# A change to a kernel

A Trainium2 kernel in raw Bass. Each change is traced through the code before it is run; then its result is given, and at the end why.

## The inputs

From the reference program:

~~~python
D_MODEL = 2048
BATCH = 1
SEQ = 512
DEPTH = 1
PLE_DIM = 256
ATT_HEADS = 16
ATT_HD = 64
ATT_W = ATT_HEADS * ATT_HD
ROT_DIM = ATT_HD // 4
ROPE_THETA = 500000.0
DILATION_CFG = ((128, 1), (512, 4), (2048, 16))
HG_HEADS = 8
HG_DK = 128
HG_DV = 128
HG_W = HG_HEADS * HG_DV
HG_F = HG_HEADS * HG_DK
HG_CHUNK = 64
MIX_W = ATT_W + HG_W
SPLITS = (ATT_W, ATT_W, ATT_W, ATT_W,
          HG_F, HG_F, HG_F, HG_W, HG_W)
IN_W = sum(SPLITS)
SPLIT_IDX = [int(i) for i in np.cumsum(SPLITS)[:-1]]
EPS = 1e-6
NEG = -1e30
DEPTH_2 = 2
HEAD_DIM = 128
RET_HEADS = 6
RET_W = RET_HEADS * HEAD_DIM
RET_CHUNK = 128
DIFF_HEADS = 4
DIFF_QK = HEAD_DIM // 2
DIFF_W = DIFF_HEADS * HEAD_DIM
Q_BLOCK = 128
LRU_W = 768
LRU_BLOCKS = 8
LRU_BW = LRU_W // LRU_BLOCKS
CONV_W = 4
LRU_C = 8.0
D_MIX = RET_W + DIFF_W + LRU_W
SPLIT_SIZES = (RET_W, RET_W, RET_W, RET_W,
               DIFF_W, DIFF_W, DIFF_W, DIFF_W,
               LRU_W, LRU_W)
D_IN = sum(SPLIT_SIZES)
def setup_inputs(seed=0):
    out = dict(first_inputs(seed))
    for name, value in second_inputs(seed + 1).items():
        if name != "x":
            out[name + "_2"] = value
    return out
def setup_inputs(seed=0):
    import zlib
    import numpy as np
    out = dict(_drawn_inputs(seed))
    spreads = {}
    factors = {'lb_fwd': 8.0,
     'lb_bwd': 8.0,
     'diff_lambda_k1_2': 2.853,
     'diff_subln_g_2': 3.597,
     'lru_ba_2': 64.0,
     'lru_bx_2': 63.673,
     'lru_conv_b_2': 3.939}
    for name, (base, spread) in spreads.items():
        noise = np.random.default_rng([zlib.crc32(name.encode()), seed]).standard_normal(out[name].shape)
        drawn = base * np.exp(spread * noise) if base else spread * noise
        out[name] = __import__('jax').numpy.asarray(drawn.astype(out[name].dtype))
    for name, factor in factors.items():
        out[name] = (out[name] * factor).astype(out[name].dtype)
    return out
~~~

## The kernel

This version passes the check below. Parts that the changes do not touch are left out, as marked.

~~~python
from contextlib import ExitStack
import numpy as np
import concourse.bass as bass
from concourse import mybir
F32 = mybir.dt.float32
F32R = mybir.dt.float32r
U8 = mybir.dt.uint8
I32 = mybir.dt.int32
ACT = mybir.ActivationFunctionType
ALU = mybir.AluOpType
AX = mybir.AxisListType
P = 128
S = 512
D = 2048
KT = D // P
EPS = 1e-6
NEG = -1e30
ROWS = 36
E_ROW = 16
PRIMED = 1
# ... lines 21 to 28 left out
LAYERS = 2
RET_HEADS, DIF_HEADS, LRU_TILES = 6, 4, 6
LRU_BW = 96
T_PP, T_HGG, T_HG, T_ATT, T_OUT, T_PG, T_L2 = 0, 2, 10, 42, 74, 90, 106
R_LX, R_RET, R_DIF, R_LG, R_OUT, PER_LAYER = 0, 6, 30, 46, 52, 68
NT = T_L2 + LAYERS * PER_LAYER
G_PRE, G_POST, G_PLE, G_HG, LBF, LBB = 0, 16, 32, 48, 49, 65
PAR1 = 81
G2_PRE, G2_POST, G2_SUB, CONV_W, CONV_B, BA, BX, LAM = 0, 16, 32, 33, 57, 63, 69, 75
# ... lines 38 to 53 left out
class Tile:
    def __init__(self, c, *terms):
        self.c, self.terms = c, terms
    def plus(self, n):
        return Tile(self.c + n, *self.terms)
    def times(self, k, add=0):
        v = self.c * k + add
        for m, i in self.terms:
            v = i * (m * k) + v
        return v
    def pair(self):
        v = self.c // 2
        for m, i in self.terms:
            v = i * (m // 2) + v
        return v
    @property
    def odd(self):
        return self.c % 2
def build(nc, wt, xT, pT, pos1, pos2, par1, par2, dlam, gw, cst, idn, masks, bias, dec, cmask, out):
    ctx = ExitStack()
    with ctx:
        sems = {}
        def sb(name, shape, dt=F32):
            return ctx.enter_context(nc.sbuf_tensor(name, shape, dt))
        def sem(name):
            if name not in sems:
                sems[name] = ctx.enter_context(nc.semaphore(name))
            return sems[name]
# ... lines 82 to 84 left out
        WH = sb("w_high", [P, KT, P], F32R)
# ... lines 86 to 89 left out
        W = sb("work", [P, ROWS, S])
# ... lines 91 to 93 left out
        ONES = sb("ones", [P, P])
        IDN = sb("identity", [P, P])
        PR1 = sb("params_1", [P, PAR1])
        PR2 = sb("params_2", [P, LAYERS, PAR2])
# ... lines 98 to 100 left out
        SM = sb("small", [P, 64])
        PRIME = sb("prime", [1, len(REUSE_SIGNALS) + 1])
        Z = [ctx.enter_context(nc.psum_tensor(f"z{i}", [P, S], F32)) for i in range(2)]
        SC = [ctx.enter_context(nc.psum_tensor(f"scores{i}", [P, S], F32)) for i in range(2)]
        TP = [ctx.enter_context(nc.psum_tensor(f"turned{i}", [P, S], F32)) for i in range(2)]
        OB = ctx.enter_context(nc.psum_tensor("o_bank", [P, S], F32))
        def row(r, n=1):
            return W[:, r, :] if n == 1 else W[:, r:r + n, :]
# ... lines 109 to 111 left out
        H = 0
        E = E_ROW
        SQ0, SQ1, ACC, RSTD = 32, 33, 34, 35
# ... lines 115 to 117 left out
        QT, KTR, VTA, QN, KN, RW, TM = 22, 23, 24, 25, 26, 27, 28
        CT1, ST1, BIAS = 29, 30, 31
        SMR, PRB, VN, PT = 0, 2, 4, 5
        CTR, STR, CTD, STD, CM, DEC = 29, 30, 31, 32, 33, 34
# ... lines 122 to 124 left out
        GW, XC = 9, 16
        SPARE = {2: SC[0], 3: SC[1]}
        PG_BANK = {2: SC[0], 3: SC[1]}
        LX_BANK = {2: SC[0], 3: SC[1], 4: TP[0], 5: TP[1]}
# ... lines 129 to 131 left out
        PH, PL = UL[:, 12:14, :], UL[:, 14:16, :]
        ROOT = TP[1]
# ... lines 134 to 136 left out
        def _(sp):
            def load(t):
                sp.dma_start(RAW[:, t.odd, :], wt[t.times(1)]).then_inc(sem("w_raw1" if t.odd else "w_raw0"), 16)
            load(Tile(0))
            load(Tile(1))
            with sp.Fori(1, NT // 2) as g:
                for o in range(2):
                    t = Tile(o, (2, g))
                    sp.wait_ge(sem("l_ready"), t.times(4, -4))
# ... lines 146 to 149 left out
        def _(pool):
# ... lines 151 to 153 left out
            def low_parts(t):
                for q in range(4):
                    pool.wait_ge(sem("h_ready"), t.times(4, q + 1))
                    pool.tensor_tensor(
                        WL[:, 4 * q:4 * q + 4, :], RAW[:, t.odd, 512 * q:512 * q + 512].rearrange("p (k c) -> p k c", k=4),
                        WH[:, 4 * q:4 * q + 4, :].bitcast(F32), ALU.subtract).then_inc(sem("l_ready"), 1)
            def low_parts_apart(t, x):
                for q in range(4):
                    pool.wait_ge(sem("h_ready"), t.times(4, q + 1))
                    pool.tensor_tensor(
                        four(XLO[x] + q), RAW[:, t.odd, 512 * q:512 * q + 512].rearrange("p (k c) -> p k c", k=4),
                        four(XHI[x] + q).bitcast(F32), ALU.subtract).then_inc(sem("l_ready"), 1)
            def add_residual(tiles):
                pool.wait_ge(sem("x0_loaded"), 16)
                pool.wait_ge(sem("h_loaded"), LAYERS * 64 + 64)
                with pool.Fori(0, tiles // 2) as i:
                    for s in range(2):
                        pool.wait_ge(sem("tile_scaled"), i * 2 + s + 1)
                        m = i * 2 + s
                        pool.tensor_tensor(W[:, m, :], W[:, m, :], MIX[:, m, :], ALU.add).then_inc(sem("h_new"), 1)
# ... lines 174 to 184 left out
        def _(pe):
            def quarter(t, q, gen=None, spare=None, behind=2):
                bank = Z[t.odd] if spare is None else spare
                if q == 0 and spare is None:
                    if t.c in (T_HGG, T_HGG + 1) and not t.terms:
                        pe.wait_ge(sem("e_out"), 16)
                    else:
                        pe.wait_ge(sem("z_free"), t.times(1, 1 - T_HGG - behind))
                pe.wait_ge(sem("l_ready"), t.times(4, q + 1))
# ... lines 194 to 199 left out
                mm.then_inc(sem("w_free"), 1)
            def three_tiles(t, gen):
                pe.wait_ge(sem("z_free"), t.times(1, -T_HGG))
                for q in range(4):
                    pe.wait_ge(sem("l_ready"), t.times(4, 8 + q + 1))
                    for k in range(4 * q, 4 * q + 4):
# ... lines 206 to 209 left out
                        for x, bank in enumerate((Z[0], Z[1], SC[0])):
                            for n, (w, u) in enumerate(((hi, UH), (hi, UL), (lo, UH))):
                                mm = pe.matmul(bank[:], w[x], u[:, k, :], start=(k == 0 and n == 0),
                                               stop=(k == KT - 1 and n == 2))
                    mm.then_inc(sem("w_free"), 3)
# ... lines 215 to 220 stand in the diff
                    mm = pe.transpose(TP[0][:, c * P:(c + 1) * P], src[:, c * P:(c + 1) * P], IDN[:])
                mm.then_inc(sem(done), 1)
            def hg_work(j, p):
                def level(n):
# ... lines 225 to 231 left out
                    if n <= 8:
                        bank = SC[n % 2]
# ... lines 234 to 249 left out
                    else:
                        pe.wait_ge(sem("hvn_ready"), j + 1)
                        pe.wait_ge(sem("hro_ready"), PRIMED + j)
                        for c in range(4):
                            bank = TP[c // 2]
# ... lines 255 to 268 left out
                if p == 14:
                    sum_rows(row(HSQ), TP[1], (sem("hsq_ready"), j + 1), "hss_done")
# ... lines 271 to 304 left out
            def ret_work(j, p, b):
                if p == 1:
                    pe.wait_ge(sem("gate_read"), PRIMED + j * 2)
                if p == 0:
                    turn_v(row(VTA), (sem("rqt_ready"), j + 1), "rv_turned")
# ... lines 310 to 322 left out
                if p == 8:
                    sum_rows(row(NRO), TP[1], (sem("rsq_ready"), j + 1), "rss_done")
# ... lines 325 to 332 left out
            def dif_work(j, p):
# ... lines 334 to 362 left out
                if p == 15:
                    sum_rows(row(NRO), TP[1], (sem("dsq_ready"), j + 1), "dss_done")
            WORK = {"hg": hg_work, "att": att_work, "ret": ret_work, "dif": dif_work}
            def step(t, work=None, j=None, between={}, behind=(2, 2, 2, 2), **kw):
                for p in range(16):
                    s, q = divmod(p, 4)
                    if t is not None:
                        quarter(t.plus(s), q, behind=behind[s])
                    if work is not None:
                        WORK[work](j, p, **kw)
                    if p in between:
                        between[p]()
# ... lines 375 to 386 left out
                    pe.wait_ge(sem("l_ready"), 4 * t + n // 2 + 1)
# ... lines 388 to 393 left out
                mm.then_inc(sem("w_free") if n % 2 else sem("e_even"), 1)
            for m in range(8):
                for q in range(4):
                    quarter(Tile(T_HGG + m), q, 0 if m == 0 else None, SPARE.get(m), 4 if m in (4, 5) else 2)
                if m == 2:
                    pe.wait_ge(sem("consts"), 16)
                    pe.wait_ge(sem("ones_set"), 1)
                    sum_rows(row(ACC), OB, (sem("sq_used"), PRIMED + 16), "ss_done")
            step(Tile(T_HG))
            with pe.Fori(1, HG_HEADS) as i:
                step(Tile(T_HG, (4, i)), work="hg", j=i - 1)
            step(Tile(T_ATT), work="hg", j=HG_HEADS - 1)
            pe.wait_ge(sem("hg_done"), PRIMED + HG_HEADS)
            with pe.Fori(1, PAIRS) as i:
# ... lines 408 to 414 stand in the diff
                    quarter(Tile(T_PG + m), q, None, PG_BANK.get(m), 4)
            with pe.Fori(3, KT // 2) as i:
# ... lines 417 to 423 stand in the diff
                    for q in range(4):
                        quarter(Tile(T_L2 + R_LX + m, (PER_LAYER, l)), q, None, LX_BANK[m])
                        if m == 4 and q == 1:
                            sum_rows(row(ACC), OB, (sem("sq_used"), PRIMED + l * 32 + 64), "ss_done")
                step(Tile(T_L2 + R_RET, (PER_LAYER, l)), behind=(6, 6, 2, 2))
# ... lines 429 to 436 left out
                with pe.Fori(1, DIF_HEADS) as i:
                    step(Tile(T_L2 + R_DIF, (PER_LAYER, l), (4, i)),
                         work="dif", j=l * DIF_HEADS + i - 1)
                step(Tile(T_L2 + R_LG, (PER_LAYER, l)), work="dif", j=l * DIF_HEADS + DIF_HEADS - 1)
                for m in range(4, LRU_TILES):
# ... lines 442 to 448 stand in the diff
                n = t.plus(1)
                act.wait_ge(sem("w_raw1" if n.odd else "w_raw0"), n.pair() * 16 + 16)
                act.wait_ge(sem("w_free"), t.times(4, q + 1) if taken is None else taken)
                act.activation(WH[:, 4 * q:4 * q + 4, :],
                               RAW[:, n.odd, 512 * q:512 * q + 512].rearrange("p (k c) -> p k c", k=4),
                               ACT.Copy).then_inc(sem("h_ready"), 1)
            def high_apart(t, q, x):
                act.wait_ge(sem("w_raw1" if t.odd else "w_raw0"), t.pair() * 16 + 16)
                act.activation(four(XHI[x] + q),
                               RAW[:, t.odd, 512 * q:512 * q + 512].rearrange("p (k c) -> p k c", k=4),
                               ACT.Copy).then_inc(sem("h_ready"), 1)
            def copy(dst, src, done=None, **kw):
                i = act.activation(dst, src, ACT.Copy, **kw)
                if done:
                    i.then_inc(sem(done), 1)
            def inv_root(bank, dst, width, wait, done, out=None):
                act.wait_ge(*wait)
                act.activation(dst, bank[:], ACT.Ln, bias=CS[:, C_EPS:C_EPS + 1], scale=1.0 / width)
                act.drain()
                act.activation(dst if out is None else out, dst, ACT.Exp, scale=-0.5).then_inc(sem(done), 1)
            def gate_exp(t, src=RW, dst=TM, done="gexp"):
                act.wait_ge(sem("z_free"), t.times(1, -T_HGG + 1))
                act.activation(row(dst), row(src), ACT.Exp, scale=-1.0).then_inc(sem(done), 1)
            def gate_sigmoid(n):
# ... lines 473 to 477 left out
                act.activation(row(TM), row(TM), ACT.Exp, scale=-1.0).then_inc(sem("gexp"), 1)
            def hg_work(j, p):
# ... lines 480 to 500 left out
                if p == 13:
                    act.wait_ge(sem("hav_done"), PRIMED + j + 1)
                    act.activation(row(HSQ), OB[:], ACT.Square).then_inc(sem("hsq_ready"), 1)
                if p == 14:
                    act.wait_ge(sem("hg_done"), PRIMED + j)
                    inv_root(TP[1], row(HRO), P, (sem("hss_done"), j + 1), "hro_ready")
# ... lines 507 to 524 left out
            def ret_work(j, p, load=None, b=None, cl=None):
                if p == 9:
                    if cl is not None:
                        act.wait_ge(sem("cl_ready"), cl)
                    for g in range(2):
                        act.wait_ge(sem("gate_done"), j * 2 + g + 1)
                        act.wait_ge(sem("scan_done"), PRIMED + j)
                        act.activation(row(LR + g), SC[g][:], ACT.Exp, bias=SM[:, 32 + 6 * g + b:33 + 6 * g + b],
                                       scale=-1.0).then_inc(sem("gate_read"), 1)
                if p == 10:
                    act.wait_ge(sem("r_ready"), j + 1)
                    act.activation(row(LA), row(LR), ACT.Exp, scale=SM[:, 44 + b:45 + b]).then_inc(sem("a_ready"), 1)
                    act.activation(MIX[:, 10 + b, :], row(LR), ACT.Exp, scale=SM[:, 50 + b:51 + b]).then_inc(sem("a_ready"), 1)
                if p == 13:
# ... lines 539 to 541 left out
                    act.activation(MIX[:, 10 + b, :], MIX[:, 10 + b, :], ACT.Exp, scale=0.5).then_inc(sem("mult_ready"), 1)
# ... lines 543 to 549 left out
                if p == 6:
                    act.wait_ge(sem("ret_done"), PRIMED + j)
                    act.wait_ge(sem("rav_done"), PRIMED + j + 1)
                    act.activation(row(NRO), OB[:], ACT.Square).then_inc(sem("rsq_ready"), 1)
                if p == 8:
                    inv_root(TP[1], row(NRO), P, (sem("rss_done"), j + 1), "rro_ready")
            def dif_work(j, p):
# ... lines 557 to 560 left out
                if p in DIF_SOFTMAX:
                    a = DIF_SOFTMAX[p]
                    w = (a + 1) * P
                    for hd in range(2):
# ... lines 565 to 567 left out
                        act.activation(row(PRB + hd)[:, 0:w], row(SMR + hd)[:, 0:w], ACT.Exp, bias=SM[:, hd:hd + 1],
                                       scale=-1.0, accum_out=SM[:, 2 + hd:3 + hd]).then_inc(sem("dexp_done"), 1)
# ... lines 570 to 575 left out
                if p == 15:
                    act.wait_ge(sem("dif_done"), PRIMED + j)
                    act.wait_ge(sem("dav_done"), PRIMED + j * 4 + 4)
                    act.activation(row(NRO), OB[:], ACT.Square).then_inc(sem("dsq_ready"), 1)
                    inv_root(TP[1], row(NRO), P, (sem("dss_done"), j + 1), "dro_ready")
            WORK = {"hg": hg_work, "att": att_work, "ret": ret_work, "dif": dif_work}
            def step(t, gate=None, gates=None, hg=False, work=None, j=None, between={}, **kw):
                for p in range(16):
                    s, q = divmod(p, 4)
                    if t is not None:
                        high(t.plus(s), q)
                    if p in between:
                        between[p]()
                    if hg and p in (3, 7, 11):
                        gate_exp(t.plus(s), SG, SE, "sg_exp")
                    if work is not None:
                        WORK[work](j, p, **kw)
                    if gate is not None and p == 15:
# ... lines 594 to 600 stand in the diff
                        act.wait_ge(*late)
                    with act.Fori(a, b) as m:
                        if new is not None:
                            act.wait_ge(sem("h_new"), m + 1 + new)
                        if scale is None:
                            act.activation(UH[:, m, :], src[:, m, :], ACT.Copy).then_inc(sem("uh_ready"), 1)
                        else:
                            act.activation(UH[:, m, :], src[:, m, :], ACT.Copy,
                                           scale=scale[:, bass.ds(m, 1)]).then_inc(sem("uh_ready"), 1)
                    if weights:
# ... lines 611 to 627 stand in the diff
                    copy(MIX[:, m, :], Z[s][:], "z_free", scale=gain[:, bass.ds(m, 1)])
                for s in range(2):
                    one(t.plus(s), s, s, n, s == 0)
                    if loads:
                        loads[s]()
# ... lines 633 to 649 stand in the diff
                                  ).then_inc(sem(done), 16)
            act.dma_start(MIX[:, 14:16, :], pT.rearrange("k p t -> p k t")).then_inc(sem("p_loaded"), 16)
            act.dma_start(PR1[:], par1).then_inc(sem("cs_loaded"), 16)
            act.dma_start(CS[:], cst).then_inc(sem("cs_loaded"), 16)
            for g in range(4):
                act.dma_start(W[:, H + 4 * g:H + 4 * g + 4, :], xT[4 * g:4 * g + 4].rearrange("m p t -> p m t")
# ... lines 656 to 663 left out
                               ACT.Copy).then_inc(sem("h_ready"), 1)
# ... lines 665 to 674 left out
                    act.wait_ge(sem("w_free"), m // 2 + 1)
# ... lines 676 to 680 left out
            for l in range(LAYERS):
                act.dma_start(PR2[:, l, :], par2[l]).then_inc(sem("par_loaded"), 16)
# ... lines 683 to 685 left out
            act.dma_start(e_dram.rearrange("m p t -> p m t"), W[:, E:E + 16, :]).then_inc(sem("e_stored"), 16)
# ... lines 687 to 693 left out
            inv_root(OB, row(RSTD), D, (sem("ss_done"), 1), "rstd_ready")
# ... lines 695 to 723 left out
            act.dma_start(W[:, BIAS:BIAS + 4, :], bias).then_inc(sem("tab1_loaded"), 16)
# ... lines 725 to 730 left out
            def finished_tile(p):
                if p == 0:
                    act.wait_ge(sem("w_free"), 4 * T_OUT)
# ... lines 734 to 740 left out
            for q in (2, 3):
                high(Tile(T_OUT), q)
            def layer_params(l):
                for n in range(2):
                    act.wait_ge(sem("lam_dot"), l + 1)
                    act.activation(SM[:, 10 + n:11 + n], SM[:, 8 + n:9 + n], ACT.Exp).then_inc(sem("lam_exp"), 1)
# ... lines 747 to 759 stand in the diff
                act.activation(row(SQ0 + s), (Z[s] if bank is None else bank)[:], ACT.Exp, scale=-1.0).then_inc(sem("z_free"), 1)
            def pg_square(m, s, cnt):
                act.wait_ge(sem("pg_prod"), cnt)
# ... lines 763 to 771 stand in the diff
            pg_evict(Tile(T_PG), 0, 32)
            pg_evict(Tile(T_PG + 1), 1, 32)
            pg_square(0, 0, 1)
            pg_evict(Tile(T_PG + 2), 0, 33, PG_BANK[2])
            pg_slot(Tile(T_PG + 3), 3, 1, ((1, 1, 2), (2, 0, 3)), PG_BANK[3])
            with act.Fori(2, KT // 2 - 1) as i:
# ... lines 778 to 804 stand in the diff
                act.dma_start(row(CTD), tabs[4]).then_inc(sem("tab2_loaded"), 16)
                for m in range(3, LRU_TILES):
# ... lines 807 to 813 stand in the diff
                act.dma_start(row(DEC), dec[0]).then_inc(sem("dec_loaded"), 16)
                act.dma_start(W[:, GW:GW + 7, :], gw[l].rearrange("p (r t) -> p r t", r=7)).then_inc(sem("gw_loaded"), 16)
                step(Tile(T_L2 + R_RET, (PER_LAYER, l)), gate=l * 16 + 16)
                for h in range(1, RET_HEADS + 1):
                    step(Tile(T_L2 + R_RET + 4 * h, (PER_LAYER, l)), gate=l * 16 + (16 + h), work="ret", j=l * RET_HEADS + h - 1,
                         load=h if h < RET_HEADS else None, b=h - 1, cl=l + 1 if h == 1 else None)
                act.wait_ge(sem("ret_done"), PRIMED + l * RET_HEADS + RET_HEADS)
                act.wait_ge(sem("scan_done"), PRIMED + l * LRU_TILES + LRU_TILES)
# ... lines 822 to 825 left out
                for m in range(4, LRU_TILES):
                    t = Tile(T_L2 + R_LG + m, (PER_LAYER, l))
                    for q in range(4):
                        high(t, q)
                    gate_sigmoid(l * 16 + 26 + m)
                    if m == 4:
                        act.wait_ge(sem("dif_done"), PRIMED + l * DIF_HEADS + DIF_HEADS)
                        act.wait_ge(sem("h_stored"), l * 64 + 64)
                        load_h(out, "h_loaded")
                act.wait_ge(sem("lru_done"), l * 6 + 5)
# ... lines 836 to 842 stand in the diff
                                      ("h_new", n + POOL_LAST, 8, POOL_LAST), ("h_last", 6, 14, 16)):
                act.wait_ge(sem(name), count)
                act.dma_start(out[a:b].rearrange("m p t -> p m t"), W[:, H + a:H + b, :]).then_inc(sem("h_stored"), 16)
            act.wait_ge(sem("h_stored"), LAYERS * 64 + 96)
        @block.vector
        def _(v):
# ... lines 849 to 852 left out
            def rstd_mul(t, dst, bank=None, taken=None):
                v.drain()
                v.wait_ge(sem("w_free"), t.times(4, 4) if taken is None else taken)
                v.tensor_tensor(dst, (Z[t.odd] if bank is None else bank)[:], row(RSTD), ALU.mult).then_inc(sem("z_free"), 1)
# ... lines 857 to 870 left out
            def rotated(t, dst, cos, sin, half, scale):
                z = Z[t.odd]
                v.drain()
                v.wait_ge(sem("w_free"), t.times(4, 4))
                v.scalar_tensor_tensor(out=row(dst), in0=z[:], scalar=scale, in1=row(cos), op0=ALU.mult, op1=ALU.mult)
                for o in range(0, P, half):
                    first = (o // half) % 2 == 0
# ... lines 878 to 883 left out
            def take_heads(done):
                v.drain()
                v.tensor_copy(row(QT), row(QN))
                v.tensor_copy(row(KTR), row(KN)).then_inc(sem(done), 1)
            def hg_prepare(j):
# ... lines 889 to 898 left out
                v.tensor_tensor(row(KS), row(KF), row(KB), ALU.add).then_inc(sem("qk_ready"), 1)
# ... lines 900 to 933 left out
            def att_work(j, p):
# ... lines 935 to 954 left out
                if p == 15:
                    v.wait_ge(sem("av_done"), PRIMED + j * 4 + 4)
                    v.tensor_tensor(MIX[:, j + 8, :], OB[:], MIX[:, j + 8, :], ALU.mult).then_inc(sem("att_done"), 1)
            def lru_work(j, p, b):
# ... lines 959 to 981 left out
                if p == 14:
# ... lines 983 to 985 left out
                    v.tensor_tensor_scan(M2, row(LA), I_, 0.0, ALU.mult, ALU.add).then_inc(sem("scan_done"), 1)
# ... lines 987 to 1000 left out
            def dif_work(j, p, m=None):
                if p in DIF_SCORES:
                    a = DIF_SCORES[p]
                    w = (a + 1) * P
                    for hd in range(2):
                        wait_apart("ds_done", j * 8 + 2 * a + hd + 1)
                        v.tensor_tensor_reduce(row(SMR + hd)[:, 0:w], SC[hd][:, 0:w], row(CM)[:, S - w:S], -1.0, 3.0e38,
                                               ALU.add, ALU.min, SM[:, hd:hd + 1]).then_inc(sem("dsm_done"), 1)
                if p in DIF_SOFTMAX:
# ... lines 1010 to 1017 left out
                    v.scalar_tensor_tensor(out=row(PRB)[:, 0:w], in0=row(PRB + 1)[:, 0:w], scalar=SM[:, 6:7],
                                           in1=row(PRB)[:, 0:w], op0=ALU.mult, op1=ALU.add).then_inc(sem("dp_ready"), 1)
# ... lines 1020 to 1026 left out
            def step(t, rot=None, scales=None, gate=None, hg=None, work=None, j=None, lru=None, take=None, between={}, **kw):
                for p in range(16):
                    s, q = divmod(p, 4)
                    if rot is not None:
                        if p in (3, 7):
                            rotated(t.plus(s), QN if p == 3 else KN, *rot, scales[s])
                        if p == 11:
                            rstd_mul(t.plus(2), row(VTA))
                    if hg is not None:
                        if p in (3, 7, 11):
                            rstd_mul(t.plus(s), row(SG))
                        if p == 15:
                            rstd_mul(t.plus(3), row(VT))
                    if lru is not None and q == 3:
                        lru_gate(t.plus(s), lru + s, s)
                    if work is not None:
                        v.drain()
                        WORK[work](j, p, **kw)
                    if p in between:
                        between[p]()
                    if hg is not None and p in (4, 8, 12):
                        v.wait_ge(sem("sg_exp"), hg * 3 + p // 4)
                        sigmoid_of(SE)
                        if p == 12:
                            v.tensor_tensor(row(Q), row(SG), row(SE), ALU.mult)
                        else:
                            d = 0 if p == 4 else 2
                            v.tensor_scalar(row(FF if p == 4 else FB), row(SE), LB[:, d + 1, :][:, hg_col(hg)],
                                            LB[:, d, :][:, hg_col(hg)], ALU.mult, ALU.add)
                    if hg is not None and p == 14:
                        hg_prepare(j if work == "hg" else None)
                    if take is not None and p == 13:
                        take_heads(take)
                    if gate is not None and p == 15:
                        gate_tile(t.plus(3), gate[0], MIX[:, gate[1], :])
            def hg_col(i):
                return bass.ds(i, 1)
# ... lines 1064 to 1077 stand in the diff
                v.wait_ge(sem("uh_ready"), m + 1 + n)
                hi = UH[:, m, :].bitcast(F32)
                if scale is None:
                    v.tensor_tensor(UL[:, m, :], src[:, m, :], hi, ALU.subtract).then_inc(sem("u_ready"), 1)
                else:
                    v.scalar_tensor_tensor(out=UL[:, m, :], in0=src[:, m, :], scalar=scale[:, bass.ds(m, 1)], in1=hi,
                                           op0=ALU.mult, op1=ALU.subtract).then_inc(sem("u_ready"), 1)
# ... lines 1085 to 1091 stand in the diff
                        i = v.tensor_copy(row(ACC), row(SQ0))
                    else:
                        i = v.tensor_tensor(row(ACC), row(ACC), row(SQ0 + s), ALU.add)
                    i.then_inc(sem("sq_used"), 1)
# ... lines 1096 to 1104 stand in the diff
                r = ROOT[:]
                r = bass.AP(r.tensor, r.offset, [r.ap[0], [0, k], [1, S]])
                v.tensor_tensor(MIX[:, m:m + k, :], MIX[:, m:m + k, :], r, ALU.mult)
            def add_tiles(m, k):
                v.drain()
                v.tensor_tensor(W[:, H + m:H + m + k, :], W[:, H + m:H + m + k, :], MIX[:, m:m + k, :],
                                ALU.add).then_inc(sem("h_new"), k)
            def new_operand(root, n, loaded, scale=None):
                wait_apart("root_ready", root)
# ... lines 1114 to 1193 left out
            v.memset(ONES[:], 1.0).then_inc(sem("ones_set"), 1)
# ... lines 1195 to 1200 left out
            v.tensor_tensor(SM[:, 8:16], PR1[:, LBB + 8:LBB + 16], PR1[:, LBB:LBB + 8], ALU.subtract).then_inc(sem("lb_diff"), 1)
# ... lines 1202 to 1220 left out
            v.wait_ge(sem("rstd_ready"), 1)
# ... lines 1222 to 1232 left out
            for r in (CT1, ST1):
                v.tensor_tensor(row(r), row(r), row(RSTD), ALU.mult)
# ... lines 1235 to 1237 left out
            step(Tile(T_ATT), rot=tb, scales=sc1, take="qt_ready", gate=(8, 8), work="hg", j=HG_HEADS - 1)
            with v.Fori(1, PAIRS) as i:
                step(Tile(T_ATT, (4, i)), rot=tb, scales=sc1, take="qt_ready", gate=(i + 8, i + 8), work="att", j=i - 1)
            step(None, work="att", j=PAIRS - 1, between={p: lambda p=p: low_tile(p, 16, MIX[:], None) for p in range(15)})
# ... lines 1242 to 1248 stand in the diff
                sigmoid_of(SQ0 + s)
                v.drain()
                v.tensor_tensor(MIX[:, m, :], row(SQ0 + s), MIX[:, m, :], ALU.mult).then_inc(sem("pg_prod"), 1)
            def pg_sum(s, cnt, first=False):
                v.wait_ge(sem("sq_ready"), cnt)
                if first:
                    i = v.tensor_copy(row(ACC), row(SQ0))
                else:
                    i = v.tensor_tensor(row(ACC), row(ACC), row(SQ0 + s), ALU.add)
                i.then_inc(sem("sq_used"), 1)
                v.drain()
            v.wait_ge(sem("e0_loaded"), 16)
# ... lines 1261 to 1279 stand in the diff
                v.wait_ge(sem("tab3_loaded"), l * 32 + 32)
                v.tensor_tensor(row(STD), row(STD), row(RSTD), ALU.mult)
                v.drain()
# ... lines 1283 to 1289 stand in the diff
                step(Tile(T_L2 + R_DIF, (PER_LAYER, l)), rot=(CTD, STD, 32), scales=scd, take="dqt_ready",
                     gate=(gl + 6, 6), work="ret", j=l * RET_HEADS + RET_HEADS - 1, m=5)
                with v.Fori(1, DIF_HEADS) as i:
                    step(Tile(T_L2 + R_DIF, (PER_LAYER, l), (4, i)), rot=(CTD, STD, 32), scales=scd,
                         take="dqt_ready", gate=(gl + i + 6, i + 6), work="dif", j=l * DIF_HEADS + i - 1, m=i + 5)
                step(Tile(T_L2 + R_LG, (PER_LAYER, l)), work="dif", j=l * DIF_HEADS + DIF_HEADS - 1, m=9, lru=gl + 10)
                lru_gate(Tile(T_L2 + R_LG + 4, (PER_LAYER, l)), gl + 14, 4)
# ... lines 1297 to 1300 left out
                v.wait_ge(sem("gexp"), gl + 16)
                v.tensor_tensor(row(RW), row(RW), row(TM), ALU.mult)
                v.drain()
                v.tensor_tensor(MIX[:, 15, :], MIX[:, 15, :], row(RW), ALU.mult).then_inc(sem("lru_done"), 1)
# ... lines 1305 to 1311 stand in the diff
                scale_tile(m)
            v.wait_ge(sem("h_loaded"), LAYERS * 64 + 64)
            for m in range(POOL_LAST, KT, 2):
                for o in range(2):
                    v.tensor_tensor(LAST[m + o - POOL_LAST][:], MIX[:, m + o, :], ROOT[:], ALU.mult)
                v.drain()
                for o in range(2):
                    v.tensor_tensor(W[:, m + o, :], W[:, m + o, :], LAST[m + o - POOL_LAST][:],
                                    ALU.add).then_inc(sem("h_last"), 1)
# ... lines 1321 to 1359 left out
def layout(i):
# ... lines 1361 to 1377 left out
    for l in range(LAYERS):
        cw = i["lru_conv_w_2"][l].reshape(4, LRU_TILES, P).transpose(2, 1, 0).reshape(P, 24)
# ... lines 1380 to 1408 left out
~~~

## The check

Each version is built for the chip and then run in the instruction-level simulator with its race detector on. The run must end, and the outputs must be finite and agree with the reference within bounds. A version can fail by a data race, a semaphore race, a deadlock, NaN or inf, wrong values, a read of memory that it has not written, or a refusal by the build. The simulator fills memory that was never written with NaN and refuses most reads of bytes that still belong to an earlier tile. The race detector takes semaphore waits and drains, with what follows from them, as order. Queue order serves between TensorE's matmuls and transposes, except in the row-tile case below; on another engine it does not order a compute instruction's write after an earlier compute instruction's read, whatever the distance. It also counts as data races, when nothing orders them, two engines on one PSUM bank and 32-partition quadrant, reads included; two matmuls from different row tiles of one tiling mode into one bank and quadrant; and two Pool instructions in which different Q7 cores both read or both write the same 16 partitions, the cores being counted from each operand's start partition. A wait on an engine's compute instruction covers its earlier compute instructions. Most reads of SBUF or PSUM bytes last written under another tensor's name are refused, padding included.

## Change 1, to the kernel above

~~~diff
--- before.py
+++ after.py
@@ -215,6 +215,11 @@
             def sum_rows(src, bank, wait, done):
                 pe.wait_ge(*wait)
                 pe.matmul(bank[:], ONES[:], src, start=True, stop=True).then_inc(sem(done), 1)
+            def sum_rows_last(n):
+                pe.wait_ge(sem("sq_used"), PRIMED + n + 15)
+                pe.matmul(OB[:], ONES[:], row(ACC), start=True, stop=False)
+                pe.wait_ge(sem("sq_ready"), n + 16)
+                pe.matmul(OB[:], ONES[:], row(SQ1), start=False, stop=True).then_inc(sem("sq_used"), 1)
             def turn_v(src, wait, done):
                 pe.wait_ge(*wait)
                 for c in range(4):
@@ -408,7 +413,7 @@
                 step(Tile(T_ATT, (4, i)), work="att", j=i - 1)
             step(None, work="att", j=PAIRS - 1, between={p: lambda q=q: quarter(Tile(T_OUT), q, 1) for p, q in ((7, 0), (11, 1), (14, 2))})
             slots(Tile(T_OUT), 16, gen=1, started=3)
-            sum_rows(row(ACC), OB, (sem("sq_used"), PRIMED + 32), "ss_done")
+            sum_rows_last(16)
             three_tiles(Tile(T_PG), 2)
             for m in range(3, 6):
                 for q in range(4):
@@ -417,7 +422,7 @@
                 for s in range(2):
                     for q in range(4):
                         quarter(Tile(T_PG + s, (2, i)), q)
-            sum_rows(row(ACC), OB, (sem("sq_used"), PRIMED + 48), "ss_done")
+            sum_rows_last(32)
             for l in range(LAYERS):
                 three_tiles(Tile(T_L2 + l * PER_LAYER), l * 2 + 3)
                 for m in range(3, LRU_TILES):
@@ -442,7 +447,7 @@
                     for q in range(4):
                         quarter(Tile(T_L2 + R_LG + m, (PER_LAYER, l)), q)
                 slots(Tile(T_L2 + R_OUT, (PER_LAYER, l)), 16, gen=l * 2 + 4)
-                sum_rows(row(ACC), OB, (sem("sq_used"), PRIMED + l * 32 + 80), "ss_done")
+                sum_rows_last(l * 32 + 64)
         @block.scalar
         def _(act):
             def high(t, q, taken=None):
@@ -594,7 +599,7 @@
                         gate_sigmoid(gate)
                     if gates is not None and q == 3:
                         gate_sigmoid(gates + s)
-            def operand(t, src, scale=None, new=None, late=None, weights=True, done=None):
+            def operand(t, src, scale=None, new=None, late=None, weights=True, done=None, taken=None):
                 act.wait_ge(sem("w_free"), t.times(4))
                 for q, (a, b) in enumerate(((0, 8), (8, 12), (12, 14), (14, 16))):
                     if late is not None and a == 14:
@@ -611,17 +616,21 @@
                         high(t, q)
                     if done is not None:
                         done(q, a, b)
-            def squares(t, n, taken=None):
+                    if taken is not None and q < 3:
+                        high(t.plus(2), q, taken + 3 * q)
+            def squares(t, n):
                 for m in range(KT):
                     act.wait_ge(sem("sq_used"), PRIMED + n + max(m - 1, 0))
                     act.activation(row(SQ0 + m % 2), row(H + m), ACT.Square).then_inc(sem("sq_ready"), 1)
                     if m % 4 == 3:
-                        high(t, m // 4, None if taken is None else taken + 3 * (m // 4))
-            def out_slots(t, n, gain, ss, root, loads=(), last="next"):
-                def one(tt, m, s, used, first=False, quarters=4):
+                        high(t, m // 4)
+            def out_slots(t, n, gain, root, loads=(), last="next"):
+                def one(tt, m, s, used, first=False, quarters=4, apart=None):
                     for q in range(quarters):
                         if not first:
                             high(tt, q)
+                        if apart is not None:
+                            high_apart(apart, q, 0)
                     act.wait_ge(sem("w_free"), tt.times(4, 4))
                     act.wait_ge(sem("sq_used"), PRIMED + used)
                     act.activation(row(SQ0 + s), Z[s][:], ACT.Square).then_inc(sem("sq_ready"), 1)
@@ -633,17 +642,18 @@
                 with act.Fori(1, KT // 2 - 1) as i:
                     for s in range(2):
                         one(Tile(t.c + s, *t.terms, (2, i)), i * 2 + s, s, i * 2 + n + s - 1)
-                one(t.plus(14), 14, 0, n + 13)
+                one(t.plus(14), 14, 0, n + 13, apart=t.plus(16) if last == "three" else None)
                 if last == "three":
-                    for x in range(2):
-                        for q in range(4):
-                            high_apart(t.plus(16 + x), q, x)
-                    for q in range(3):
-                        high(t.plus(17), q, t.times(4, 60 + q + 1))
-                one(t.plus(15), 15, 1, n + 14, quarters=4 if last == "next" else 0)
+                    for q in range(4):
+                        high_apart(t.plus(17), q, 1)
+                    high(t.plus(17), 0, t.times(4, 61))
+                one(t.plus(15), 15, 1, n + 14, quarters=0)
                 if last == "three":
-                    high(t.plus(17), 3, t.times(4, 64))
-                inv_root(OB, row(ACC), D, (sem("ss_done"), ss), root, ROOT[:])
+                    high(t.plus(17), 1, t.times(4, 62))
+                inv_root(OB, row(ACC), D, (sem("sq_used"), PRIMED + n + 16), root, ROOT[:])
+                if last == "three":
+                    for q in (2, 3):
+                        high(t.plus(17), q, t.times(4, 61 + q))
             def load_h(src, done):
                 for g in range(4):
                     act.dma_start(W[:, H + 4 * g:H + 4 * g + 4, :], src[4 * g:4 * g + 4].rearrange("m p t -> p m t")
@@ -747,13 +757,12 @@
                 act.wait_ge(sem("lam_abs"), l + 1)
                 act.activation(SM[:, 18:24], SM[:, 12:18], ACT.Exp, scale=-1.0).then_inc(sem("lam_e"), 1)
             layer_params(0)
-            out_slots(Tile(T_OUT), 16, PR1[:, G_POST:G_POST + 16], 2, "root_ready",
+            out_slots(Tile(T_OUT), 16, PR1[:, G_POST:G_POST + 16], "root_ready",
                       (lambda: load_h(xT, "h_loaded"), lambda: None), last="three")
             def load_e(q, a, b):
                 act.dma_start(MIX[:, a:b, :], e_dram[a:b].rearrange("m p t -> p m t")).then_inc(sem(f"e{q}_loaded"), 16)
-            operand(Tile(T_PG), W[:, H:H + 16, :], new=0, weights=False, done=load_e)
-            for q in range(4):
-                high(Tile(T_PG + 2), q, 4 * T_PG + 3 * q + 3)
+            operand(Tile(T_PG), W[:, H:H + 16, :], new=0, weights=False, done=load_e, taken=4 * T_PG + 3)
+            high(Tile(T_PG + 2), 3, 4 * T_PG + 12)
             def pg_evict(t, s, cnt, bank=None):
                 act.wait_ge(sem("sq_used"), PRIMED + cnt)
                 act.wait_ge(sem("w_free"), t.times(4, 4))
@@ -763,9 +772,11 @@
                 act.activation(row(SQ0 + s), MIX[:, m, :], ACT.Square).then_inc(sem("sq_ready"), 1)
                 act.drain()
                 copy(MIX[:, m, :], MIX[:, m, :], scale=PR1[:, G_PLE:G_PLE + 16][:, bass.ds(m, 1)])
-            def pg_slot(t, m, s, squares, bank=None):
+            def pg_slot(t, m, s, squares, bank=None, apart=None):
                 for q in range(4):
                     high(t, q)
+                    if apart is not None:
+                        high_apart(apart, q, 0)
                     if q % 2 and q // 2 < len(squares):
                         pg_square(*squares[q // 2])
                 pg_evict(t, s, m + 31, bank)
@@ -778,27 +789,29 @@
                 for s in range(2):
                     m = i * 2 + s
                     pg_slot(Tile(T_PG + s, (2, i)), m, s, ((i * 2 + (s - 1), 1 - s, i * 2 + s),))
-            pg_slot(Tile(T_PG + 14), 14, 0, ((13, 1, 14),))
-            for q in range(4):
-                high_apart(Tile(T_L2), q, 0)
+            pg_slot(Tile(T_PG + 14), 14, 0, ((13, 1, 14),), apart=Tile(T_L2))
             pg_square(14, 0, 15)
             for q in range(4):
                 high_apart(Tile(T_L2 + 1), q, 1)
-            for q in range(3):
-                high(Tile(T_L2 + 1), q, 4 * T_L2 - 4 + q + 1)
+            high(Tile(T_L2 + 1), 0, 4 * T_L2 - 3)
             pg_evict(Tile(T_PG + 15), 1, 32 + 14)
-            high(Tile(T_L2 + 1), 3, 4 * T_L2)
+            for q in range(1, 4):
+                high(Tile(T_L2 + 1), q, 4 * T_L2 - 3 + q)
             pg_square(15, 1, 16)
-            inv_root(OB, row(ACC), D, (sem("ss_done"), 3), "root_ready", ROOT[:])
+            inv_root(OB, row(ACC), D, (sem("sq_used"), PRIMED + 48), "root_ready", ROOT[:])
             for l in range(LAYERS):
                 three = 4 * (T_L2 + l * PER_LAYER)
                 operand(Tile(T_L2, (PER_LAYER, l)), W[:, H:H + 16, :], PR2[:, l, G2_PRE:G2_PRE + 16], l * 16 + 16,
-                        weights=False)
+                        weights=False, taken=three + 3)
                 act.wait_ge(sem("h_new"), l * 16 + 32)
                 for g in range(4):
                     act.dma_start(out[4 * g:4 * g + 4].rearrange("m p t -> p m t"), W[:, H + 4 * g:H + 4 * g + 4, :]
                                   ).then_inc(sem("h_stored"), 16)
-                squares(Tile(T_L2 + 2, (PER_LAYER, l)), l * 32 + 48, three + 3)
+                for m in range(KT):
+                    act.wait_ge(sem("sq_used"), PRIMED + l * 32 + 48 + max(m - 1, 0))
+                    act.activation(row(SQ0 + m % 2), row(H + m), ACT.Square).then_inc(sem("sq_ready"), 1)
+                    if m == 3:
+                        high(Tile(T_L2 + 2, (PER_LAYER, l)), 3, three + 12)
                 act.wait_ge(sem("w_free"), three + 12)
                 act.dma_start(row(CTR), tabs[2]).then_inc(sem("tab2_loaded"), 16)
                 act.dma_start(row(STR), tabs[3]).then_inc(sem("tab2_loaded"), 16)
@@ -807,7 +820,7 @@
                     for q in range(4):
                         high(Tile(T_L2 + R_LX + m, (PER_LAYER, l)), q)
                         if m == 4 and q == 2:
-                            inv_root(OB, row(RSTD), D, (sem("ss_done"), l * 2 + 4), "rstd_ready")
+                            inv_root(OB, row(RSTD), D, (sem("ss_done"), l + 2), "rstd_ready")
                 act.wait_ge(sem("h_stored"), l * 64 + 64)
                 act.dma_start(row(STD), tabs[5]).then_inc(sem("tab3_loaded"), 16)
                 act.dma_start(row(CM), cmask).then_inc(sem("tab3_loaded"), 16)
@@ -836,7 +849,7 @@
                 operand(Tile(T_L2 + R_OUT, (PER_LAYER, l)), MIX[:], late=(sem("lru_done"), l * 6 + 6))
                 if l + 1 < LAYERS:
                     layer_params(l + 1)
-                out_slots(Tile(T_L2 + R_OUT, (PER_LAYER, l)), l * 32 + 64, PR2[:, l, G2_POST:G2_POST + 16], l * 2 + 5, "root_ready",
+                out_slots(Tile(T_L2 + R_OUT, (PER_LAYER, l)), l * 32 + 64, PR2[:, l, G2_POST:G2_POST + 16], "root_ready",
                           last="three" if l + 1 < LAYERS else "none")
             n = LAYERS * 16 + 16
             for name, count, a, b in (("h_new", n + 4, 0, 4), ("h_new", n + 8, 4, 8), ("h_last", 2, 10, 12), ("h_last", 4, 12, 14),
@@ -1064,14 +1077,14 @@
             def lru_gate(t, n, b):
                 gate_tile(t, n, row(RW))
                 v.tensor_tensor(MIX[:, 10 + b, :], MIX[:, 10 + b, :], row(RW), ALU.mult).then_inc(sem("lru_done"), 1)
-            def lru_conv(t, m, l, taken):
-                rstd_mul(t, row(QN), LX_BANK.get(m), taken)
-                v.drain()
+            def lru_conv(m, l):
+                v.drain()
+                x = XC + m + 1
                 cw = lambda n: PR2[:, l, CONV_W + 4 * m + n:CONV_W + 4 * m + n + 1]
-                v.tensor_scalar(row(XC + m), row(QN), cw(3), PR2[:, l, CONV_B + m:CONV_B + m + 1], ALU.mult, ALU.add)
+                v.tensor_scalar(row(XC + m), row(x), cw(3), PR2[:, l, CONV_B + m:CONV_B + m + 1], ALU.mult, ALU.add)
                 for n in range(1, 4):
                     v.drain()
-                    i = v.scalar_tensor_tensor(out=row(XC + m)[:, n:S], in0=row(QN)[:, 0:S - n], scalar=cw(3 - n),
+                    i = v.scalar_tensor_tensor(out=row(XC + m)[:, n:S], in0=row(x)[:, 0:S - n], scalar=cw(3 - n),
                                                in1=row(XC + m)[:, n:S], op0=ALU.mult, op1=ALU.add)
                 i.then_inc(sem("xc_ready"), 1)
             def low_tile(m, n, src, scale):
@@ -1085,7 +1098,7 @@
             def low(n, src, scale=None, a=0, b=KT):
                 with v.Fori(a, b) as m:
                     low_tile(m, n, src, scale)
-            def sum_squares(n):
+            def sum_squares(n, last=True):
                 def one(s, cnt, first=False):
                     v.wait_ge(sem("sq_ready"), cnt)
                     if first:
@@ -1096,9 +1109,12 @@
                     v.drain()
                 one(0, n + 1, True)
                 one(1, n + 2)
-                with v.Fori(1, KT // 2) as i:
+                with v.Fori(1, KT // 2 - 1) as i:
                     for s in range(2):
                         one(s, i * 2 + n + s + 1)
+                one(0, n + 15)
+                if last:
+                    one(1, n + 16)
             def scale_tile(m):
                 v.tensor_tensor(MIX[:, m, :], MIX[:, m, :], ROOT[:], ALU.mult).then_inc(sem("tile_scaled"), 1)
             def scale_tiles(m, k):
@@ -1242,7 +1258,7 @@
             v.drain()
             low_tile(15, 16, MIX[:], None)
             layer_params(0)
-            sum_squares(16)
+            sum_squares(16, last=False)
             new_operand(1, 32, 64)
             def pg_tile(m, s, cnt):
                 v.wait_ge(sem("z_free"), cnt)
@@ -1261,19 +1277,26 @@
             for s in range(2):
                 pg_tile(s, s, T_PG + s - 1)
                 pg_sum(s, 32 + s + 1, s == 0)
-            for a, b, loads in ((1, 4, ()), (4, 6, (1,)), (6, 8, (2, 3))):
+            for a, b, loads in ((1, 4, ()), (4, 6, (1,)), (6, 7, (2, 3))):
                 for q in loads:
                     v.wait_ge(sem(f"e{q}_loaded"), 16)
                 with v.Fori(a, b) as i:
                     for s in range(2):
                         pg_tile(i * 2 + s, s, i * 2 + (T_PG + s - 1))
                         pg_sum(s, i * 2 + 32 + s + 1)
+            pg_tile(14, 0, T_PG + 13)
+            pg_sum(0, 47)
+            pg_tile(15, 1, T_PG + 14)
             for l in range(LAYERS):
                 new_operand(l + 2, l * 32 + 48, l * 64 + 64, PR2[:, l, G2_PRE:G2_PRE + 16])
                 sum_squares(l * 32 + 48)
                 wait_apart("rstd_ready", l + 2)
                 for m in range(LRU_TILES):
-                    lru_conv(Tile(T_L2 + R_LX + m, (PER_LAYER, l)), m, l, 4 * (T_L2 + l * PER_LAYER) + 12 if m < 3 else None)
+                    if m == LRU_TILES - 1:
+                        for n in range(2):
+                            lru_conv(n, l)
+                    rstd_mul(Tile(T_L2 + R_LX + m, (PER_LAYER, l)), row(XC + m + 1), LX_BANK.get(m),
+                             4 * (T_L2 + l * PER_LAYER) + 12 if m < 3 else None)
                 v.wait_ge(sem("tab2_loaded"), l * 48 + 48)
                 for r in (CTR, STR, CTD):
                     v.tensor_tensor(row(r), row(r), row(RSTD), ALU.mult)
@@ -1283,7 +1306,8 @@
                 scr = (1.0, 128 ** -0.5)
                 scd = (64 ** -0.5, 1.0)
                 gl = l * 16 + 16
-                step(Tile(T_L2 + R_RET, (PER_LAYER, l)), rot=(CTR, STR, 64), scales=scr, take="rqt_ready", gate=(gl, 0))
+                step(Tile(T_L2 + R_RET, (PER_LAYER, l)), rot=(CTR, STR, 64), scales=scr, take="rqt_ready", gate=(gl, 0),
+                     between={p: lambda m=m: lru_conv(m, l) for p, m in ((0, 2), (4, 3), (7, 4), (9, 5))})
                 for h in range(1, RET_HEADS):
                     step(Tile(T_L2 + R_RET + 4 * h, (PER_LAYER, l)), rot=(CTR, STR, 64), scales=scr,
                          take="rqt_ready", gate=(gl + h, h), work="ret", j=l * RET_HEADS + h - 1, m=h - 1)
@@ -1305,7 +1329,7 @@
                 low(l * 32 + 64, MIX[:], a=8)
                 if l + 1 < LAYERS:
                     layer_params(l + 1)
-                sum_squares(l * 32 + 64)
+                sum_squares(l * 32 + 64, last=False)
                 v.drain()
             wait_apart("root_ready", LAYERS + 2)
             with v.Fori(0, POOL_LAST) as m:
~~~

### Trace

**Step 1. The hunks in order.**
- PE gains `sum_rows_last(n)`: ACC into OB (start), then SQ1 into OB (accumulate), with `sq_used` +1. It replaces three `sum_rows(... "ss_done")` calls.
- ACT `operand` gains `taken`: casts tile t+3 quarters 0 to 2 into WH inside its loop.
- ACT `squares` loses `taken`.
- ACT `out_slots` loses `ss`. Slot 14 gains `apart=t.plus(16)`, which interleaves `high_apart` with `high`. Tile 17 and 18 casts move, and `inv_root` waits on `sq_used`.
- The T_OUT call, the T_PG operand and the T_PG+2 casts follow.
- `pg_slot` gains `apart`; slot 14 passes `Tile(T_L2)`. Later casts are reordered, and `inv_root` waits `sq_used` PRIMED + 48.
- The layer's squares are written out, with one `high` at m == 3. `ss_done` becomes l + 2.
- Vector: `lru_conv` reads row XC+m+1 and is split from `rstd_mul`. `sum_squares(last=False)` drops the sixteenth add, the pg loop ends at 7, and four convolutions move into the first retention step.

**Step 2. Sum in two matmuls.** Does the sixteenth square arrive once? With n=16, the vector does counts 17 and 18, the loop i=1..6 gives 19 to 30, and `one(0, n + 15)` gives 31: fifteen increments. PE waits `PRIMED + 31`, reads ACC, waits `sq_ready` 32, reads SQ1, and brings `sq_used` to PRIMED+32. All sixteen squares are counted. The second matmul has start=False directly after a start=True over the same bank and partitions, so it adds, as the Trainium skill's PSUM page states for set written-bits.

Can other increments meet a `sq_used` wait? PE's increment follows the vector's fifteenth through its wait. The next vector increment needs `sq_ready` 33, which ACT issues after `pg_evict(Tile(T_PG), 0, 32)` has waited PRIMED+32. The increments form one chain, so there is no semaphore race here.

**Step 3. ACC, OB and ss_done.** `inv_root(OB, row(ACC), ..., (sem("sq_used"), PRIMED + n + 16)` overwrites ACC. Both matmuls are covered by PE's increment on the second, and the vector's last ACC write is covered by PE's wait. `ss_done` now comes from the initial sum (1) and one per layer at m == 4, so l + 2 is 2, then 3. That matches.

In the gate phase the vector loop (6,7) covers tiles 12 and 13; `pg_tile(14, 0, T_PG + 13)` equals the old i=7, s=0 value 14 + T_PG − 1, and tile 15 gets T_PG+14. `pg_sum(0, 47)` gives the PRIMED+47 that `sum_rows_last(32)` waits for. Those counts agree.

**Step 4. Which tile does `high` cast?** `n = t.plus(1)`, and RAW is read at `n.odd`. So `high(t.plus(14), q)` casts tile 15 of the group into WH quarter q after `w_free` reaches 4(t+14)+q+1, then `h_ready` +1. `high_apart(t.plus(16), q, 0)` casts tile 16 into XHI[0] and also does `h_ready` +1.

**Step 5. The order of h_ready in slot 14.** For T_OUT, t=74; tile 15 of the group is 89 and tile 16 is 90. Through tile 88 the count is 4·89 = 356. Before the change, ACT did 89 q0..q3 (357 to 360) and then 90 q0..q3 (361 to 364). The new loop is

`high(tt, q)` then `if apart is not None: high_apart(apart, q, 0)`

so by hand:
- 357: tile 89 q0
- 358: tile 90 q0
- 359: tile 89 q1
- 360: tile 90 q1
- 361: tile 89 q2
- 362: tile 90 q2
- 363: tile 89 q3
- 364: tile 90 q3

The total at the end is the same; the middle is not.

**Step 6. Does Pool's wait follow the new order?** Pool's `low_parts` has `pool.wait_ge(sem("h_ready"), t.times(4, q + 1))` and then subtracts `WH[:, 4 * q:4 * q + 4, :]` from RAW. For t=89 it waits 357, 358, 359, 360. No hunk touches Pool.
- q=0 at 357: tile 89 q0 is written. Good.
- q=1 at 358: the increment is that of tile 90's apart cast. WH[:, 4:8, :] still holds tile 88's quarter 1, and ACT's cast of 89 q1 comes after, at 359.
- q=2 at 359: tile 89 q2 is written only at 361.
- q=3 at 360: written only at 363.

Is there another order between Pool's read of WH[:, 4:8, :] and ACT's write? ACT's cast of 89 q1 waits `w_raw1` (tile 89 loaded, long met) and `w_free` 4·88+2, which is PE's tile 88 quarter 1. Neither depends on Pool's low part of 89 q1. Pool waits only for 358. The two accesses are on two engines with nothing between them. The body that calls Pool's functions is left out, but the wait is inside `low_parts`, whichever loop calls it; `low_parts_apart` carries the same thresholds.

**Step 7. Consequences.** Pool's subtraction yields tile 89's raw weights minus tile 88's high part wherever it runs early, and `l_ready` then rises, letting PE's `quarter` (wait `t.times(4, q + 1)`) read WH of tile 89 q1 before or while ACT casts it. SP's load of tile 91 into the odd RAW slot waits `l_ready` 4·90 = 360, which can now come before ACT has read 89 q3 from RAW. These are further unordered pairs.

Could a hang come first? `high_apart` for tile 90 q0 needs the load of tile 90, which waits `l_ready` 4·89 = 356, i.e. low parts of tile 88. Their casts all finished in slot 13. So ACT proceeds, and no cycle stands before the race.

**Step 8. The same shape in `pg_slot`.** `pg_slot(Tile(T_PG + 14), ..., apart=Tile(T_L2))` alternates tile 105's WH casts with tile 106's apart casts, against Pool waits 4·105+q+1. The same mismatch, later.

**Step 9. `operand(..., taken=...)`.** With weights=False the only casts there are tile t+3 quarters 0, 1, 2, and q3 follows (after the loop, or at m == 3). The count order remains q0 to q3, thresholds 3, 6, 9, 12 as before. This one holds.

**Step 10. Convolution rows.** `rstd_mul` writes rows 17 to 22; convolution m reads row XC+m+1 and writes XC+m, whose raw input convolution m−1 has already consumed, with a drain at its head. Convolutions 0 and 1 come before the multiply of m=5. Row 22 is QT; convolution 5 runs at p=9 and `take_heads` writes QT at p=13. Nothing breaks in the printed lines.

**Step 11. Weighing.** The sum split, counts and row moves hold. The interleaved casts break the counting contract between ACT and Pool at tile T_OUT+15, on every schedule as seen by order alone. Wrong numbers would follow too, but the unordered read and write of WH should be reported first. The forecast is a data race between Pool's low-part subtraction and ACT's cast of WH.

Verdict before the run: it fails with a data race (chance of passing: 4 in 100).

### Result

The version failed with a data race.

~~~text
RaceCondition: Single-core race (core 0)
READ(w_high) without proper synchronization with prior op WRITE(w_high) which is Activation instruction #787, but this READ is only synchronized with Activation instructions through #786.
Prior Instruction I-10216 : ACT Activation wait:S[w_free]>=354 out=[dt.float32r@w_high_set+512:[[2048, 128], [1, 512]]] in=[dt.float32@w_raw_set+2560:[[4096, 128], [1, 512]], 0, 1, 0] func=ActivationFunctionType.Copy  update:S[h_ready]++1
Current Instruction I-138 :  PL TensorTensor wait:S[h_ready]>=R[Pool_tmp_135] out=[dt.float32r@w_low_set+512:[[2048, 128], [1, 512]]] in=[dt.float32@w_raw_set+2560:[[4096, 128], [1, 512]], dt.float32@w_high_set+512:[[2048, 128], [1, 512]]] op=AluOpType.subtract  update:S[l_ready]++1
~~~

## Trying a fix

Steps 5 and 6 found this: in the message, ACT #787, waiting `w_free` 354, is tile 89's quarter 1, while Pool's 358 came from tile 90. Step 8's `pg_slot` slips alike. Interleaved apart casts must withhold `h_ready` until both tiles finish; that keeps the interleaving.

~~~diff
--- before.py
+++ after.py
@@ -458,9 +458,11 @@
                                RAW[:, n.odd, 512 * q:512 * q + 512].rearrange("p (k c) -> p k c", k=4),
                                ACT.Copy).then_inc(sem("h_ready"), 1)
-            def high_apart(t, q, x):
+            def high_apart(t, q, x, count=1):
                 act.wait_ge(sem("w_raw1" if t.odd else "w_raw0"), t.pair() * 16 + 16)
-                act.activation(four(XHI[x] + q),
-                               RAW[:, t.odd, 512 * q:512 * q + 512].rearrange("p (k c) -> p k c", k=4),
-                               ACT.Copy).then_inc(sem("h_ready"), 1)
+                i = act.activation(four(XHI[x] + q),
+                                   RAW[:, t.odd, 512 * q:512 * q + 512].rearrange("p (k c) -> p k c", k=4),
+                                   ACT.Copy)
+                if count:
+                    i.then_inc(sem("h_ready"), count)
             def copy(dst, src, done=None, **kw):
                 i = act.activation(dst, src, ACT.Copy, **kw)
@@ -631,5 +633,5 @@
                             high(tt, q)
                         if apart is not None:
-                            high_apart(apart, q, 0)
+                            high_apart(apart, q, 0, 4 if q == 3 else 0)
                     act.wait_ge(sem("w_free"), tt.times(4, 4))
                     act.wait_ge(sem("sq_used"), PRIMED + used)
@@ -777,5 +779,5 @@
                     high(t, q)
                     if apart is not None:
-                        high_apart(apart, q, 0)
+                        high_apart(apart, q, 0, 4 if q == 3 else 0)
                     if q % 2 and q // 2 < len(squares):
                         pg_square(*squares[q // 2])
~~~

Counts 357 to 360 now come only from tile 89's casts. Tile 90's last cast adds four, reaching 364; a wait for 361 is then met by that increment and covers the three earlier apart casts. Totals stay as before, and tile 91's load needs only `l_ready` 360, so no cycle appears. The gate phase follows the same pattern. The remaining risk is a fault the first one hid: the rows behind `XHI` or the moved convolutions, whose definitions are partly left out. Chance of passing: 82 in 100.

The patched version passed the check.

The pass confirms the interleaving and the held-back count together; the patched version was not run on a chip. It cures the fault: Pool's waits for tiles 89, 105 and 173 again follow their own casts. "must withhold" until both tiles finish is too strong: withholding until tile 89's fourth cast is enough, since that cast could add four and so count the three apart casts before it. Given up: Pool can start quarter 0 of tile 90, 106 or 174 only after the fourth apart cast. No hunk was tested alone.

## Why change 1 failed

The rule comes from the code: Pool finds its quarter by position in one count, to which both `high` and `high_apart` add. Before the change, casting all of one tile before the next tile's apart casts protected the read.

A run on a chip could give wrong values: the Trainium skill's architecture page says engines synchronize only through semaphores, so Pool may subtract tile 88's high part.

The trace in hindsight. Steps 5 and 6 decided it, and they hold. Step 7's consequence for PE rests on `slots`, whose body is left out, and SP's further lines are unseen too; the result does not show either.

Step 8's second place is the same fault, and the patched version mends it alike. The trace missed a third place: layer 0 calls `out_slots` with `last="three"`, so slot 14 there alternates tile 173's casts with tile 174's apart casts; the patch in `out_slots` mends it too. That version keeps the split sum, the `taken` casts and the moved convolutions of steps 2, 3, 9 and 10, and its pass settles those doubts for the checker.

To carry over. When a change reorders the instructions that increment one counting semaphore, list the count after each increment and compare it with the consumer's threshold for each piece; an unchanged total proves nothing about the middle.
